# A change to a kernel

A Trainium2 kernel in Tile. Each change is traced through the code before it is run; then its result is given, and at the end why.

## The inputs

From the reference program:

~~~python
D_MODEL = 1024
BATCH = 1
SEQ = 256
DEPTH = 1
HEAD_DIM = 64
SCALE = HEAD_DIM ** -0.5
EPS = 1e-6
NEG = -1e30
DIL_PAIRS = ((128, 1), (512, 4), (2048, 16))
N_DIL_GROUPS = len(DIL_PAIRS)
HEADS_A = 8
WIDTH_A = N_DIL_GROUPS * HEADS_A * HEAD_DIM
OUT_A = HEADS_A * HEAD_DIM
ROT_DIM_A = HEAD_DIM // 4
THETA_PARTIAL = 500000.0
HEADS_B_Q = 8
HEADS_B_KV = 2
WIDTH_B_Q = HEADS_B_Q * HEAD_DIM
WIDTH_B_KV = HEADS_B_KV * HEAD_DIM
OUT_B = WIDTH_B_Q
Q_BLOCK = 128
GRID_W = 64
THETA_AXIAL = 10000.0
N_BRANCHES = 2
IN_COLS = 3 * WIDTH_A + WIDTH_B_Q + 2 * WIDTH_B_KV + N_BRANCHES * D_MODEL
N_EXPERTS = 32
TOP_K = 4
D_FF = 1024
SWIGLU_LIMIT = 7.0
SWIGLU_ALPHA = 1.702
EXPERT_BLOCK = 128
DEPTH_2 = 2
N_MIXERS = 3
GDN_DK = 128
GDN_DV = 128
GDN_HEADS = D_MODEL // GDN_DK
GDN_CONV = 4
GDN_CHUNK = 64
GDN_QK = GDN_HEADS * GDN_DK
GDN_V = GDN_HEADS * GDN_DV
GDN_IN = 2 * GDN_QK + 2 * GDN_V + 2 * GDN_HEADS
MOBA_DH = 128
MOBA_HEADS = D_MODEL // MOBA_DH
MOBA_BLOCK = 256
def setup_inputs(seed=0):
    out = dict(first_inputs(seed))
    for name, value in second_inputs(seed + 1).items():
        if name != "x":
            out[name + "_2"] = value
    return out
def setup_inputs(seed=0):
    import zlib
    import numpy as np
    out = dict(_drawn_inputs(seed))
    spreads = {}
    factors = {'qn_a': 3.053,
     'kn_a': 5.092,
     'qn_b': 3.459,
     'b_gate_up': 4.705,
     'b_down': 5.343,
     'a_norm_g_2': 22.807}
    for name, (base, spread) in spreads.items():
        noise = np.random.default_rng([zlib.crc32(name.encode()), seed]).standard_normal(out[name].shape)
        drawn = base * np.exp(spread * noise) if base else spread * noise
        out[name] = jnp.asarray(drawn.astype(out[name].dtype))
    for name, factor in factors.items():
        out[name] = (out[name] * factor).astype(out[name].dtype)
    return out
~~~

## The kernel

This version passes the check below. Parts that the changes do not touch are left out, as marked.

~~~python
import math
from contextlib import ExitStack
import numpy as np
import concourse.bass as bass
import concourse.tile as tile
from concourse import mybir
from concourse.bass import ds
from concourse._compat import with_exitstack
F32 = mybir.dt.float32
F32R = mybir.dt.float32r
I32 = mybir.dt.int32
U32 = mybir.dt.uint32
AF = mybir.ActivationFunctionType
OP = mybir.AluOpType
AX = mybir.AxisListType
D = 1024
S = 256
NE = 32
NEG = -1e30
RING = 8
ALPHA = (2 * 2) ** 0.25
def bcast(ap, n):
    return bass.AP(tensor=ap.tensor, offset=ap.offset, ap=[[0, n]] + [list(x) for x in ap.ap])
class Ring:
    def __init__(self, nc, pool, plan, depth):
        self.nc, self.pool, self.plan, self.depth = nc, pool, plan, depth
        self.tiles, self.at, self.freed = [], 0, 0
    def _load(self):
        i = len(self.tiles)
        if i >= len(self.plan):
            return
        shape, parts = self.plan[i]
        t = self.pool.tile([128, 2048], F32, name="ring")
        n = int(np.prod(shape))
        v = t[:, :n]
        if len(shape) == 2:
            v = v.rearrange("p (a b) -> p a b", a=shape[0])
        elif len(shape) == 3:
            v = v.rearrange("p (a b c) -> p a b c", a=shape[0], b=shape[1])
        for dst, src in parts:
            self.nc.sync.dma_start(dst(v), src)
        self.tiles.append(v)
    def prime(self):
        while len(self.tiles) < min(self.depth, len(self.plan)):
            self._load()
    def get(self):
        v = self.tiles[self.at]
        self.tiles[self.at] = None if False else v
        self.at += 1
        return v
    def free(self):
        self.freed += 1
        self._load()
@with_exitstack
def kernel_body(ctx: ExitStack, tc: tile.TileContext, a, out, dbg=None):
# ... lines 56 to 58 left out
    P = nc.NUM_PARTITIONS
    cst = ctx.enter_context(tc.tile_pool(name="cst", bufs=1))
    ringp = ctx.enter_context(tc.tile_pool(name="ringp", bufs=RING))
    split = ctx.enter_context(tc.tile_pool(name="split", bufs=3))
    psum = ctx.enter_context(tc.tile_pool(name="psum", bufs=2, space=bass.MemoryType.PSUM))
    plan = []
    same = lambda v: v
    def cols(w, k0, nk, c0, n):
        return w[k0 * 128:(k0 + nk) * 128, c0:c0 + n].rearrange("(k p) c -> p k c", p=128)
    w_in = a["w_in"]
    def plan_cols(w, c0, n=512, nk=8, per=4):
        for k in range(0, nk, per):
            plan.append(((per, n), [(same, cols(w, k, per, c0, n))]))
    plan_cols(w_in, 4608)
    plan_cols(w_in, 5120, 256, 8, 8)
    for hp in range(4):
        for g in range(3):
            for k in range(0, 8, 4):
                plan.append(((4, 384), [(same, cols(w_in, k, 4, (hp * 3 + g) * 384, 384))]))
    plan_cols(w_in, 5376)
    plan_cols(w_in, 5376 + 512)
# ... lines 80 to 96 left out
    ZG = ((Z0 + 672, 368), (Z0, 336), (Z0 + 336, 336))
# ... lines 98 to 105 left out
    def plan_ffn(i):
        w13, w2 = a["f_w13"][i], a["f_w2"][i]
        for j in range(11):
            plan_cols(w13, j * 256, 256, 8, 8)
            plan_cols(w13, 2816 + j * 256, 256, 8, 8)
        plan_cols(w2, 0, 1024, 22, 2)
# ... lines 112 to 118 left out
    ring = Ring(nc, ringp, plan, RING)
    def const(name, shape, src, eng=nc.scalar):
        t = cst.tile(shape, F32, name=name)
        eng.dma_start(t, src)
        return t
    b1 = ctx.enter_context(ExitStack())
    res = b1.enter_context(tc.tile_pool(name="res1", bufs=1))
    wk = b1.enter_context(tc.tile_pool(name="wk1", bufs=2))
    xp = wk.tile([128, 2, D], F32, name="big8", bufs=1)
# ... lines 128 to 131 left out
    maskA = res.tile([128, 2, 512], F32)
    nc.scalar.dma_start(maskA, a["c_mask_a"].rearrange("(t p) k -> p t k", p=128))
    rope_a = res.tile([128, 2, 3, 16], F32)
    nc.scalar.dma_start(rope_a[:, :, 0:2, :], a["c_rope_a"].rearrange("(t p) (c d) -> p t c d", p=128, c=2))
    rope_b = res.tile([128, 2, 2, 64], F32)
    nc.scalar.dma_start(rope_b, a["c_rope_b"].rearrange("(t p) (c d) -> p t c d", p=128, c=2))
    gqk_a = res.tile([128, 2, 3, 64], F32)
    nc.scalar.dma_start(gqk_a[:, 0], bcast(a["qn_a"], 128))
    nc.scalar.dma_start(gqk_a[:, 1], bcast(a["kn_a"], 128))
    gqk_b = res.tile([128, 2, 64], F32)
# ... lines 142 to 145 left out
    ones = cst.tile([128, 128], F32)
# ... lines 147 to 151 left out
    mhalf = cst.tile([128, 32], F32)
    nc.gpsimd.memset(mhalf, -0.5)
    def rsqrt(dst, src, scale, eps):
        n = dst.shape[-1]
        nc.gpsimd.tensor_scalar(dst, src, scale, eps, op0=OP.mult, op1=OP.add)
        nc.gpsimd.tensor_tensor(dst, dst, mhalf[:, :n], op=OP.pow)
    def f32(ap):
        return ap.bitcast(F32)
    class Halves:
        def __init__(self, n_tiles, unit, ahead=2):
            self.left, self.unit, self.ahead = n_tiles, unit, ahead
            self.q, self.cur, self.pos = [], None, 0
        def _emit(self):
# ... lines 165 to 172 left out
            wh = split.tile([128, 1024], F32R, name="wh")
            wl = split.tile([128, 1024], F32R, name="wl")
# ... lines 175 to 187 left out
        def get(self):
            while len(self.q) <= self.ahead and self._emit():
                pass
            return self.q.pop(0)
    def dense_tok(ps, xh, xl, hv, nk, n, unit, k0=0, first=True, last=True):
        for k in range(nk):
            if k % unit == 0:
                wh, wl = hv.get()
            for t in range(2):
                hs = xh[:, k0 + k, t * 128:(t + 1) * 128]
                ls = xl[:, k0 + k, t * 128:(t + 1) * 128]
                u = k % unit
                o = ps[:, t, :n]
                nc.tensor.matmul(o, hs, wh[:, u], start=first and k == 0, stop=False)
                nc.tensor.matmul(o, hs, wl[:, u], start=False, stop=False)
                nc.tensor.matmul(o, ls, wh[:, u], start=False, stop=last and k == nk - 1)
    def transposed(dst_fn, src, nd, evac):
        for k in range(0, nd, 2):
            pt = psum.tile([128, 2, 256], F32, name="tp")
            for kk in range(2):
                for t in range(2):
                    nc.tensor.transpose(pt[:, kk, t * 128:(t + 1) * 128],
                                        src[:, t, (k + kk) * 128:(k + kk + 1) * 128], ident)
            evac(k, pt)
    ss = wk.tile([128, 24], F32, name="ss")
    sq = wk.tile([128, 2, 512], F32, name="sq", bufs=1)
    hT_h = res.tile([128, 8, S], F32R)
    hT_l = res.tile([128, 8, S], F32R)
    rs = wk.tile([128, 24], F32, name="rs")
# ... lines 217 to 222 left out
    def evac_h(k, pt):
        for kk in range(2):
            nc.scalar.activation(hT_h[:, k + kk], pt[:, kk], AF.Copy, scale=g_mix[:, k + kk:k + kk + 1])
            nc.vector.scalar_tensor_tensor(hT_l[:, k + kk], pt[:, kk], g_mix[:, k + kk:k + kk + 1],
                                           f32(hT_h[:, k + kk]), op0=OP.mult, op1=OP.subtract)
    transposed(None, hx, 8, evac_h)
    def qk_a(ps, which, dstT):
        q = wk.tile([128, 2, 6, 64], F32, name="qn")
        gain = gqk_a[:, which, :, None, :].to_broadcast([128, 3, 2, 64])
        n = 384
        sqt = wk.tile([128, 2, 512], F32, name="sq", bufs=1)
        nc.scalar.activation(sqt[:, :, :n], ps[:, :, :n], AF.Square)
        s_ = wk.tile([128, 24], F32, name="ss")
        r_ = wk.tile([128, 24], F32, name="rs")
# ... lines 237 to 245 left out
        tmp = wk.tile([128, 2, 6, 16], F32, name="rtmp")
# ... lines 247 to 252 left out
        for g0, ng in ((0, 2), (2, 1)):
            pt = psum.tile([128, 2, 256], F32, name="tp")
# ... lines 255 to 259 left out
    def qk_b(ps, which, dstT, nh):
        q = wk.tile([128, 2, 8, 64], F32, name="tmp4")[:, :, :nh]
        n, nb = nh * 64, nh // 2
        sqt = wk.tile([128, 2, 512], F32, name="sq", bufs=1)
        nc.scalar.activation(sqt[:, :, :n], ps[:, :, :n], AF.Square)
        s_ = wk.tile([128, 24], F32, name="ss")
        r_ = wk.tile([128, 24], F32, name="rs")
# ... lines 267 to 275 left out
        tmp = wk.tile([128, 2, 8, 64], F32, name="tmp4")[:, :, :nh]
# ... lines 277 to 285 left out
        for b0 in range(0, nb, 2):
            pt = psum.tile([128, 2, 256], F32, name="tp")
# ... lines 288 to 293 left out
    oA_h = res.tile([128, 4, S], F32R)
    oA_l = res.tile([128, 4, S], F32R)
    oB_h = res.tile([128, 4, S], F32R)
    oB_l = res.tile([128, 4, S], F32R)
    QA, KA, VA = {}, {}, {}
    def att_a(hp):
        q, k, v = QA[hp], KA[hp], VA[hp]
        Pm, PT = {}, {}
        def scores(h, t):
            sc = psum.tile([128, 512], F32, name="sc")
# ... lines 304 to 309 left out
            pm = wk.tile([128, 512], F32, name="pm", bufs=4)
            mx = wk.tile([128, 4], F32, name="mx", bufs=4)
# ... lines 312 to 318 left out
        def flip(h):
            pt = wk.tile([128, 8, 128], F32, name="pt")
            for half in range(2):
                tp = psum.tile([128, 4, 128], F32, name="tp")
# ... lines 323 to 331 left out
        def pv(h, o):
            pt = PT[h]
            oo = o[64 * h:64 * h + 64]
            vs = lambda g, t: v[:, t, g, 64 * h:64 * h + 64]
            pq = pt.rearrange("p (b t) k -> p b (t k)", t=2)
            nc.tensor.matmul(oo, vs(0, 0), pq[:, 0], start=True, stop=False, skip_group_check=True)
            nc.tensor.matmul(oo, vs(0, 1), pq[:, 1], start=False, stop=False, skip_group_check=True)
            for g in (1, 2):
                for t in range(2):
                    nc.tensor.matmul(oo[:, t * 128:(t + 1) * 128], vs(g, t), pt[:, 2 + 2 * g + t],
                                     start=False, stop=(g == 2), skip_group_check=True)
# ... lines 343 to 348 left out
        o = psum.tile([128, 256], F32, name="sc")
# ... lines 350 to 353 left out
    def att_b(b):
        Pm, PT = {}, {}
        def scores(x):
            sc = psum.tile([128, 2, 256], F32, name="sc")
# ... lines 358 to 360 left out
            pm = wk.tile([128, 2, 256], F32, name="pm", bufs=4)
            mx = wk.tile([128, 8], F32, name="mxb", bufs=4)
# ... lines 363 to 371 left out
        def flip(x):
            tp = psum.tile([128, 2, 256], F32, name="tp")
            for kt in range(2):
                for t in range(2):
                    nc.tensor.transpose(tp[:, kt, t * 128:(t + 1) * 128], Pm[x][:, t, kt * 128:(kt + 1) * 128], ident)
            pt = wk.tile([128, 8, 128], F32, name="pt")[:, :4].rearrange("p (a b) c -> p a (b c)", a=2)
            nc.vector.tensor_copy(pt, tp)
            PT[x] = pt
# ... lines 380 to 383 left out
        o = psum.tile([128, 256], F32, name="sc")
# ... lines 385 to 390 left out
    qB = res.tile([128, 4, S], F32)
    kB = res.tile([128, 1, S], F32)
    vB = res.tile([128, 2, 128], F32)
    ps = psum.tile([128, 2, 512], F32, name="mm")
    dense_tok(ps, hT_h, hT_l, Halves(2, 2), 8, 512, 2)
    qk_b(ps, 0, qB, 8)
    ps = psum.tile([128, 2, 512], F32, name="mm")
# ... lines 398 to 401 left out
    for hp in range(4):
        QA[hp] = wk.tile([128, 3, S], F32, name="qa")
        KA[hp] = wk.tile([128, 3, S], F32, name="ka")
        VA[hp] = wk.tile([128, 2, 3, 128], F32, name="va")
        for g in range(3):
            ps = psum.tile([128, 2, 512], F32, name="mm")
# ... lines 408 to 414 left out
    gb = wk.tile([128, 2, D], F32, name="big8", bufs=1)
    nc.gpsimd.dma_start(gb.rearrange("p a b -> p (a b)"), bcast(a["b_gate"], 128))
    acc = cst.tile([128, 2, D], F32)
    merged = acc
    sig = {}
    def gates(br):
        hv = Halves(4, 2)
        for c in range(2):
            ps = psum.tile([128, 2, 512], F32, name="mm")
            dense_tok(ps, hT_h, hT_l, hv, 8, 512, 2)
            sig[c] = wk.tile([128, 2, 512], F32, name="tmp4")
            nc.vector.tensor_tensor(sig[c], ps, gb[:, br, None, c * 512:(c + 1) * 512].to_broadcast([128, 2, 512]),
                                    op=OP.add)
            nc.scalar.activation(sig[c], sig[c], AF.Sigmoid)
    def branch(br, oh, ol):
        hv = Halves(2, 2)
        for c in range(2):
            ps = psum.tile([128, 2, 512], F32, name="mm")
            dense_tok(ps, oh, ol, hv, 4, 512, 2)
            m = merged[:, :, c * 512:(c + 1) * 512]
            if br == 0:
                nc.vector.tensor_tensor(m, ps, sig[c], op=OP.mult)
            else:
                nc.vector.tensor_tensor(sig[c], ps, sig[c], op=OP.mult)
                nc.vector.tensor_tensor(m, m, sig[c], op=OP.add)
# ... lines 440 to 444 left out
    def evac_m(k, pt):
        for kk in range(2):
            nat = pt[:, kk].rearrange("p (r j i) -> p i j r", r=4, j=4)
            v = lambda t: t[:, k + kk].rearrange("p (i j r) -> p i j r", j=4, r=4)
            nc.scalar.activation(v(mT_h), nat, AF.Copy)
            nc.vector.tensor_tensor(v(mT_l), nat, v(f32(mT_h)), op=OP.subtract)
    transposed(None, merged, 8, evac_m)
    xn = wk.tile([128, 2, D], F32, name="big8", bufs=1)
    nc.scalar.dma_start(xn, a["x"].rearrange("(t p) d -> p t d", p=128))
    hv = Halves(4, 2)
    for c in range(2):
        ps = psum.tile([128, 2, 512], F32, name="mm")
# ... lines 457 to 464 left out
    mres = b2.enter_context(tc.tile_pool(name="mres", bufs=1))
    mp = b2.enter_context(tc.tile_pool(name="mp", bufs=2))
    g_ffn_row = mres.tile([128, D], F32)
    nc.gpsimd.dma_start(g_ffn_row, bcast(a["norm_ffn_row"], 128))
    bgu = mres.tile([128, NE * 16], F32)
    nc.gpsimd.dma_start(bgu, a["b_gate_up"])
    b_down = mres.tile([NE, D], F32)
    nc.gpsimd.dma_start(b_down, a["b_down"])
    x1T = mp.tile([128, 8, S], F32, name="big8", bufs=1)
    def evac_x1(k, pt):
        nc.scalar.activation(x1T[:, k:k + 2], pt, AF.Copy)
    transposed(None, acc, 8, evac_x1)
    lp = psum.tile([128, 2, NE], F32, name="sc")
# ... lines 478 to 480 left out
    ssm = mres.tile([128, 2], F32)
    rsm = mres.tile([128, 2], F32)
    sqm = mp.tile([128, 2, 512], F32, name="ysb")
# ... lines 484 to 486 left out
    lg = mres.tile([128, 2, NE], F32)
    mx8 = mres.tile([128, 2, 8], F32)
    ix8 = mres.tile([128, 2, 8], U32)
    ixf = mres.tile([128, 2, 8], F32)
# ... lines 491 to 495 left out
    oh = mres.tile([128, 2, 4, NE], F32)
# ... lines 497 to 499 left out
    sel = mres.tile([128, 2, NE], F32)
    nc.vector.tensor_reduce(sel, oh.rearrange("p t j e -> p t e j"), axis=AX.X, op=OP.add)
    rkp = psum.tile([128, 3, NE], F32, name="sc")
# ... lines 503 to 507 left out
    rk = mres.tile([128, 2, NE], F32)
    nc.vector.scalar_tensor_tensor(rk, rkp[:, :2], 1.0, sel, op0=OP.add, op1=OP.mult)
    nc.vector.tensor_scalar(rk, rk, -1.0, None, op0=OP.add)
    cmax = mres.tile([128, 1], F32)
    cmaxi = mres.tile([128, 1], I32)
    nc.vector.tensor_reduce(cmax, rkp[:, 2], axis=AX.X, op=OP.max)
    nc.vector.tensor_copy(cmaxi, cmax)
    g4 = mres.tile([128, 2, 4], F32)
    gsum = mres.tile([128, 4], F32)
# ... lines 517 to 521 left out
    gm = mres.tile([128, 2, NE], F32)
# ... lines 523 to 525 left out
    h2 = mp.tile([128, 2, D], F32, name="big8", bufs=1)
    h2_h = mres.tile([128, 2, D], F32R)
    h2_l = mres.tile([128, 2, D], F32R)
# ... lines 529 to 532 left out
    gmT = mres.tile([NE, S], F32)
    tp = psum.tile([128, 2, 128], F32, name="tp")
# ... lines 535 to 537 left out
    for t in range(2):
        for n in range(2):
            o = psum.tile([128, 512], F32, name="tp")
# ... lines 541 to 543 left out
    def gather(rks, n, xe):
        ps = mp.tile([128, 2, n, 64], F32R, name="psel%d" % n)
# ... lines 546 to 549 left out
        for k in range(0, 8, 2):
            tp = psum.tile([128, 2, 256], F32, name="tp")
# ... lines 552 to 558 left out
    def gate_up(x, wt, bias):
        ps = psum.tile([128, 2, 512], F32, name="mm")
# ... lines 561 to 567 left out
        gu = mp.tile([128, 2, 512], F32, name="gu")
        act = mp.tile([128, 8, 64], F32, name="act", bufs=3)
        for n in range(2):
            nc.scalar.activation(gu[:, n], ps[:, n], AF.Copy)
            tp = psum.tile([128, 4, 128], F32, name="tp")
            for j in range(4):
                nc.tensor.transpose(tp[:, j], gu[:, n, j * 128:(j + 1) * 128], ident)
            g = mp.tile([128, 4, 64], F32, name="g")
            u = mp.tile([128, 4, 64], F32, name="u")
            sg = mp.tile([128, 4, 64], F32, name="sg")
# ... lines 578 to 586 left out
    def combine(y, rks, gms, rows):
        g = mp.tile([128, 2, 128], F32, name="gsel")
# ... lines 589 to 592 left out
        tp = psum.tile([128, 2, 128], F32, name="tp")
        for t in range(2):
            nc.tensor.transpose(tp[:rows, t], g[:, t, :rows], ident)
        gT = mp.tile([128, 2, 128], F32, name="gT")
        nc.vector.tensor_copy(gT[:rows], tp[:rows])
        for t in range(2):
            for n in range(2):
                o = psum.tile([128, 512], F32, name="sc")
# ... lines 601 to 604 left out
    with tc.If(most > 64):
        with tc.For_i(0, NE, 1) as e:
            rke = mp.tile([128, 2, 1], F32, name="rke", bufs=1)
            gme = mp.tile([128, 2, 1], F32, name="gme", bufs=1)
            be = mp.tile([128, 16], F32, name="be", bufs=1)
# ... lines 610 to 612 left out
            for w in range(1, 4):
                rkw = mp.tile([128, 2, 1], F32, name="rkw")
                nc.vector.tensor_scalar(rkw, rke, -64.0 * w, None, op0=OP.add)
                xe = mp.tile([128, 8, 64], F32, name="xe1", bufs=1)
                gather(lambda t: rkw[:, t], 1, xe)
                def wt(k):
                    if k is None:
                        return None
                    w_ = mp.tile([128, 2048], F32, name="big8", bufs=1)
                    nc.sync.dma_start(w_, a["w_gate_up"][ds(e, 1), k * 128:(k + 1) * 128, :]
                                      .rearrange("a p f -> p (a f)"))
                    return w_
                act = gate_up(lambda k: xe[:, k], wt, be)
                ps = psum.tile([128, 2, 512], F32, name="mm")
                for k in range(8):
                    w_ = mp.tile([128, 2048], F32, name="big8", bufs=1)
# ... lines 629 to 633 left out
                y = mp.tile([128, 2, 512], F32, name="ysb")
                nc.scalar.activation(y[:64], ps[:64], AF.Copy)
                combine(y, lambda t, h: rkw[:, t], lambda t, h: gme[:, t], 64)
    def free_ring(k):
        if k is None:
            ring.free()
            return None
        return ring.get()
    for e in range(0, NE, 2):
        if e % 4 == 0:
            xe = mp.tile([128, 8, 256], F32, name="xe")
# ... lines 645 to 649 left out
        ps = psum.tile([128, 2, 512], F32, name="mm")
# ... lines 651 to 660 left out
        y = mp.tile([128, 2, 512], F32, name="ysb")
# ... lines 662 to 667 left out
    r2 = ctx.enter_context(tc.tile_pool(name="r2", bufs=1))
    xT_h = r2.tile([128, 8, S], F32R)
    xT_l = r2.tile([128, 8, S], F32R)
    res_t = acc
    lncol = r2.tile([128, 4, 2, 8], F32)
    nc.gpsimd.dma_start(lncol, a["c_ln_cols"].rearrange("p (l c k) -> p l c k", l=4, c=2))
    def evac_plain(k, pt):
        nc.scalar.activation(xT_h[:, k:k + 2], pt, AF.Copy)
        nc.vector.tensor_tensor(xT_l[:, k:k + 2], pt, f32(xT_h[:, k:k + 2]), op=OP.subtract)
    transposed(None, res_t, 8, evac_plain)
    def dense_feat(ps, hv, nf, unit, k):
        wh, wl = hv.get()
        for u in range(unit):
            for f in range(nf):
                c = slice(f * 128, (f + 1) * 128)
                o = ps[:, f]
                first = k + u == 0 and f % 2 == 0
                nc.tensor.matmul(o, wh[:, u, c], xT_h[:, k + u], start=first, stop=False, skip_group_check=True)
                nc.tensor.matmul(o, wl[:, u, c], xT_h[:, k + u], start=False, stop=False, skip_group_check=True)
                nc.tensor.matmul(o, wh[:, u, c], xT_l[:, k + u], start=False, stop=k + u == 7, skip_group_check=True)
    def layer_norm(ln, pool, want_T=True):
        x = res_t
        gb = pool.tile([128, 2048], F32, name="lnrow", bufs=1)
        nc.gpsimd.dma_start(gb, bcast(a["c_ln_rows"][ln], 128))
        gb = gb.rearrange("p (a b) -> p a b", a=2)
        st = pool.tile([128, 2, 2, 6], F32, name="bnst")
        mv = pool.tile([128, 2, 2], F32, name="bnmv")
        rstd = pool.tile([128, 2], F32, name="lnrs")
# ... lines 696 to 702 left out
        if want_T:
            def evac(k, pt):
                for kk in range(2):
                    gc_, bc_ = lncol[:, ln, 0, k + kk:k + kk + 1], lncol[:, ln, 1, k + kk:k + kk + 1]
                    full = pool.tile([128, S], F32, name="lnfull")
                    nc.scalar.activation(xT_h[:, k + kk], pt[:, kk], AF.Identity, scale=gc_, bias=bc_)
                    nc.vector.tensor_scalar(full, pt[:, kk], gc_, bc_, op0=OP.mult, op1=OP.add)
                    nc.vector.tensor_tensor(xT_l[:, k + kk], full, f32(xT_h[:, k + kk]), op=OP.subtract)
# ... lines 711 to 714 left out
    def out_proj(oh, ol):
        hv = Halves(4, 2)
        for c in range(2):
            ps = psum.tile([128, 2, 512], F32, name="mm")
            dense_tok(ps, oh, ol, hv, 8, 512, 2)
            s_ = slice(c * 512, (c + 1) * 512)
            nc.vector.scalar_tensor_tensor(res_t[:, :, s_], res_t[:, :, s_], ALPHA, ps, op0=OP.mult, op1=OP.add)
    def ffn(i, ln, last):
        with tc.tile_pool(name="ff1_%d" % i, bufs=1) as fr, tc.tile_pool(name="ff2_%d" % i, bufs=2) as fw:
            aT_h = fr.tile([128, 22, S], F32R)
            aT_l = fr.tile([128, 22, S], F32R)
            hv = Halves(22, 4)
            for j in range(11):
                ps = psum.tile([128, 2, 2, 256], F32, name="mm")
# ... lines 729 to 731 left out
                s_ = fw.tile([128, 2, 256], F32, name="silu")
# ... lines 733 to 737 left out
            pss = [psum.tile([128, 2, 512], F32, name="mm") for _ in range(2)]
# ... lines 739 to 753 left out
    def gdn():
        with tc.tile_pool(name="gd1", bufs=1) as gr, tc.tile_pool(name="gd2", bufs=2) as gw:
            conv = gr.tile([128, 8, 3, 4], F32)
            nc.gpsimd.dma_start(conv, a["a_conv"].rearrange("p (h f j) -> p h f j", h=8, f=3))
            dtb = gr.tile([128, 8], F32)
            nc.gpsimd.dma_start(dtb, bcast(a["a_dt_bias"], 128))
            alog = gr.tile([128, 8], F32)
            nc.gpsimd.dma_start(alog, bcast(a["a_a_log"], 128))
            ng = gr.tile([128, 1], F32)
            nc.gpsimd.dma_start(ng, a["a_norm_g"])
            cmask = gr.tile([128, 128], F32)
            nc.gpsimd.dma_start(cmask, a["c_causal"])
            upper = gr.tile([128, 128], F32)
            nc.gpsimd.dma_start(upper, a["c_upper"])
            lev = gr.tile([128, 7, 128], F32)
            nc.gpsimd.dma_start(lev, a["c_levels"].rearrange("p (l c) -> p l c", l=7))
            O = gr.tile([128, 2, D], F32)
            ba = gr.tile([128, 2, 16], F32)
            def zproj(groups, ba=None):
                hv = Halves(2 * len(groups), 2)
                for i, (c0, n) in enumerate(groups):
                    ps = psum.tile([128, 2, 512], F32, name="mm")
                    dense_tok(ps, xT_h, xT_l, hv, 8, n, 2)
                    nz = min(n, Z0 + D - c0)
                    if ba is not None:
                        nc.vector.tensor_copy(ba, ps[:, :, nz:n])
                    z = gr.tile([128, 2, 352], F32, name="z%d" % (0 if ba is not None else 1))[:, :, :nz]
                    nc.scalar.activation(z, ps[:, :, :nz], AF.Silu)
                    yield c0 - Z0, z
            z0 = next(zproj(ZG[:1], ba))
            sm = lambda nm: gr.tile([128, 2, 8], F32, name=nm)
            beta, x_, ax, e_, u_, d_, i0, g_ = [sm("gs%d" % i) for i in range(8)]
            bl, al = ba[:, :, 0:8], ba[:, :, 8:16]
            V = nc.vector
# ... lines 788 to 805 left out
            gp = psum.tile([128, 3, 8], F32, name="sc")
# ... lines 807 to 809 left out
            gc_ = gr.tile([128, 3, 8], F32)
            V.tensor_copy(gc_, gp)
            eg1 = gr.tile([128, 8], F32)
            kd0 = gr.tile([128, 8], F32)
# ... lines 814 to 816 left out
            dT = gr.tile([128, 8, 2, 128], F32)
            egR = gr.tile([128, 8, 128], F32)
            for t in range(2):
                for h0 in (0, 4):
                    rp = psum.tile([128, 4, 128], F32, name="sc")
                    for h in range(4):
                        nc.tensor.matmul(rp[:, h], g_[:, t, h0 + h:h0 + h + 1].to_broadcast([128, 128]), upper,
                                         start=True, stop=True)
                    for h in range(4):
# ... lines 826 to 831 left out
            cs = [slice(0, 128), slice(128, 256)]
            T4 = [(hh, t) for hh in range(2) for t in range(2)]
            def project(p):
                qkv = gw.tile([128, 2048], F32, name="big")[:, :1536].rearrange("p (a b c) -> p a b c", a=2, b=3)
                for hh in range(2):
                    h = 2 * p + hh
                    ps = psum.tile([128, 4, 256], F32, name="mm")
                    for k in range(0, 8, 2):
                        dense_feat(ps, hv, 3, 2, k)
                    for f in range(3):
                        w_ = lambda j: conv[:, h, f, j:j + 1]
                        nc.scalar.activation(qkv[:, hh, f], ps[:, f], AF.Copy, scale=w_(3))
                        for sft in range(1, 4):
                            V.scalar_tensor_tensor(qkv[:, hh, f, sft:], ps[:, f, :S - sft], w_(3 - sft),
                                                   qkv[:, hh, f, sft:], op0=OP.mult, op1=OP.add)
                    nc.scalar.activation(qkv[:, hh], qkv[:, hh], AF.Silu)
                return qkv
            def chunks(p, qkv):
                hs = slice(2 * p, 2 * p + 2)
                ssq = gw.tile([128, 2, 2, 2], F32, name="ssq")
                rr = gw.tile([128, 2, 2, 2], F32, name="rr")
                flat = lambda x: x.rearrange("p a b c -> p (a b c)")
                tpq = []
                for hh in range(2):
                    tq = psum.tile([128, 2, 2, 128], F32, name="tp")
                    tpq.append(tq)
                    for i in range(2):
                        for t in range(2):
                            nc.tensor.transpose(tq[:, i, t], qkv[:, hh, i, cs[t]], ident)
                    for i in range(2):
                        for t in range(2):
                            sq_ = gw.tile([128, 128], F32, name="gsq")
                            nc.scalar.activation(sq_, tq[:, i, t], AF.Square, accum_out=ssq[:, hh, i, t:t + 1])
                    rsqrt(rr[:, hh].rearrange("p a b -> p (a b)"), ssq[:, hh].rearrange("p a b -> p (a b)"), 1.0, 1e-6)
                rq, rk_ = rr[:, :, 0], rr[:, :, 1]
                cb = gw.tile([128, 2, 2], F32, name="cb")
                ck = gw.tile([128, 2, 2], F32, name="ck")
                cq = gw.tile([128, 2, 2, 2], F32, name="cq")
                V.tensor_tensor(cb, rk_, beta[:, :, hs].rearrange("p t h -> p h t"), op=OP.mult)
                V.tensor_tensor(ck[:, :, 0], rk_[:, :, 0], kd0[:, hs], op=OP.mult)
                V.scalar_tensor_tensor(ck[:, :, 1], cb[:, :, 1], -1.0, eg1[:, hs], op0=OP.mult, op1=OP.mult)
                V.tensor_scalar(cq[:, 0], rq, 128.0 ** -0.5, None, op0=OP.mult)
                V.tensor_tensor(cq[:, 1], cq[:, 0], cq[:, 0], op=OP.mult)
                kf = gw.tile([128, 2, 2, 128], F32, name="kf")
                vb = gw.tile([128, 2, 2, 128], F32, name="vb")
                for hh, t in T4:
                    nc.scalar.activation(kf[:, hh, t], tpq[hh][:, 1, t], AF.Copy, scale=ck[:, hh, t:t + 1])
                tpv = psum.tile([128, 2, 2, 128], F32, name="tp")
                for hh, t in T4:
                    nc.tensor.transpose(tpv[:, hh, t], qkv[:, hh, 2, cs[t]], ident)
                V.tensor_tensor(vb, tpv, beta[:, :, hs].rearrange("p t h -> p h t")[:, :, :, None]
                                .to_broadcast([128, 2, 2, 128]), op=OP.mult)
                rp = psum.tile([128, 2, 2, 128], F32, name="sc")
                for hh, t in T4:
                    nc.tensor.matmul(rp[:, hh, t], cb[:, hh, t:t + 1].to_broadcast([128, 128]), ident,
                                     start=True, stop=True)
                dTp = dT[:, hs]
                t1 = gw.tile([128, 2, 2, 128], F32, name="BT")
                V.tensor_tensor(t1, rp, dTp, op=OP.mult)
                LT = gw.tile([128, 2, 2, 128], F32, name="LT")
                AT = gw.tile([128, 2, 2, 128], F32, name="AT")
                for i, dst in ((1, LT), (0, AT)):
                    kk_ = psum.tile([128, 2, 2, 128], F32, name="sc")
                    for hh, t in T4:
                        nc.tensor.matmul(kk_[:, hh, t], qkv[:, hh, 1, cs[t]], qkv[:, hh, i, cs[t]],
                                         start=True, stop=True)
                    for hh, t in T4:
                        V.scalar_tensor_tensor(dst[:, hh, t], kk_[:, hh, t], rr[:, hh, 1, t:t + 1],
                                               (t1 if i else dTp)[:, hh, t], op0=OP.mult, op1=OP.mult)
                W = gw.tile([128, 4, 128], F32, name="W")
                L4 = LT.rearrange("p a b c -> p (a b) c")
                lv = lambda l: lev[:, l, None, :].to_broadcast([128, 4, 128])
                V.tensor_tensor(W, L4, lv(0), op=OP.mult)
                V.tensor_tensor(W, ident[:, None, :].to_broadcast([128, 4, 128]), W, op=OP.subtract)
                for l in range(1, 7):
                    tx = psum.tile([128, 4, 128], F32, name="tp")
                    for i in range(4):
                        nc.tensor.transpose(tx[:, i], W[:, i], ident)
                    X = gw.tile([128, 4, 128], F32, name="X")
                    nc.scalar.activation(X, tx, AF.Copy)
                    pb = psum.tile([128, 4, 128], F32, name="sc")
                    for i in range(4):
                        nc.tensor.matmul(pb[:, i], L4[:, i], X[:, i], start=True, stop=True)
                    BT = gw.tile([128, 4, 128], F32, name="BT")
                    V.tensor_tensor(BT, pb, lv(l), op=OP.mult)
                    pz = psum.tile([128, 4, 128], F32, name="sc")
                    for i in range(4):
                        nc.tensor.matmul(pz[:, i], BT[:, i], W[:, i], start=True, stop=True)
                    V.tensor_tensor(W, W, pz, op=OP.subtract)
                qd = gw.tile([128, 2, 128], F32, name="qd")
                V.tensor_tensor(qd, qkv[:, :, 0, 128:], egR[:, hs], op=OP.mult)
                pw = psum.tile([128, 4, 128], F32, name="sc")
                uw = gw.tile([128, 4, 128], F32, name="X")
                for hh in range(2):
                    nc.tensor.matmul(pw[:, hh], W[:, 2 * hh], vb[:, hh, 0], start=True, stop=True)
                for hh in range(2):
                    nc.tensor.matmul(pw[:, 2 + hh], kf[:, hh, 1], W[:, 2 * hh + 1], start=True, stop=True)
                nc.scalar.activation(uw, pw, AF.Copy)
                p1 = psum.tile([128, 4, 128], F32, name="sc")
                sv = gw.tile([128, 4, 128], F32, name="BT")
                for hh in range(2):
                    nc.tensor.matmul(p1[:, hh], kf[:, hh, 0], uw[:, hh], start=True, stop=True)
                V.tensor_copy(sv[:, :2], p1[:, :2])
                for hh in range(2):
                    nc.tensor.matmul(p1[:, 2 + hh], W[:, 2 * hh + 1], vb[:, hh, 1], start=True, stop=False)
                    nc.tensor.matmul(p1[:, 2 + hh], uw[:, 2 + hh], sv[:, hh], start=False, stop=True)
                V.tensor_copy(sv[:, 2:], p1[:, 2:])
                po = psum.tile([128, 2, 2, 128], F32, name="sc")
                for hh in range(2):
                    nc.tensor.matmul(po[:, hh, 0], AT[:, hh, 0], uw[:, hh], start=True, stop=True)
                    nc.tensor.matmul(po[:, hh, 1], qd[:, hh], sv[:, hh], start=True, stop=False)
                    nc.tensor.matmul(po[:, hh, 1], AT[:, hh, 1], sv[:, 2 + hh], start=False, stop=True)
                sso = gw.tile([128, 2, 2], F32, name="sso")
                ro = gw.tile([128, 2, 2], F32, name="ro")
                for hh, t in T4:
                    sq_ = gw.tile([128, 128], F32, name="gsq")
                    nc.scalar.activation(sq_, po[:, hh, t], AF.Square, accum_out=sso[:, hh, t:t + 1])
                V.tensor_tensor(sso, sso, cq[:, 1], op=OP.mult)
                rsqrt(ro.rearrange("p a b -> p (a b)"), sso.rearrange("p a b -> p (a b)"), 1.0 / 128, 1e-6)
                V.tensor_tensor(ro, ro, cq[:, 0], op=OP.mult)
                for hh, t in T4:
                    h = 2 * p + hh
                    nc.scalar.activation(O[:, t, h * 128:(h + 1) * 128], po[:, hh, t], AF.Copy,
                                         scale=ro[:, hh, t:t + 1])
            for p in range(4):
                chunks(p, project(p))
            zg = zproj(ZG[1:])
            for c0, z in (z0, next(zg), next(zg)):
                c = slice(c0, c0 + z.shape[2])
                V.tensor_tensor(O[:, :, c], O[:, :, c], z, op=OP.mult)
            oT_h = gw.tile([128, 8, S], F32R, name="big")
            oT_l = gw.tile([128, 8, S], F32R, name="big")
            for h in range(8):
                to = psum.tile([128, 2, 128], F32, name="tp")
                for t in range(2):
                    nc.tensor.transpose(to[:, t], O[:, t, h * 128:(h + 1) * 128], ident)
                tof = to.rearrange("p a b -> p (a b)")
                nc.scalar.activation(oT_h[:, h], tof, AF.Copy, scale=ng)
                V.scalar_tensor_tensor(oT_l[:, h], tof, ng, f32(oT_h[:, h]), op0=OP.mult, op1=OP.subtract)
            out_proj(oT_h, oT_l)
            layer_norm(0, gw)
    def moba():
        with tc.tile_pool(name="mo1", bufs=1) as gr, tc.tile_pool(name="mo2", bufs=2) as gw:
            rope = gr.tile([128, 2, 2, 32], F32)
            nc.gpsimd.dma_start(rope, a["c_rope_m"].rearrange("(t p) (c d) -> p t c d", p=128, c=2))
            cmask = gr.tile([128, 256], F32)
            nc.gpsimd.memset(cmask[:, :128], 0.0)
            nc.gpsimd.dma_start(cmask[:, 128:], a["c_causal_q"])
            oT_h = gr.tile([128, 8, S], F32R)
            oT_l = gr.tile([128, 8, S], F32R)
            sc_ = 128.0 ** -0.5
            V = nc.vector
            hv = Halves(12, 2)
            for half in range(2):
                T = {}
                for i in range(2):
                    ps = psum.tile([128, 2, 512], F32, name="mm")
                    dense_tok(ps, xT_h, xT_l, hv, 8, 512, 2)
                    q = gw.tile([128, 2, 4, 128], F32, name="q")
                    nc.scalar.activation(q.rearrange("p t h d -> p t (h d)"), ps, AF.Copy)
                    tmp = gw.tile([128, 2, 4, 32], F32, name="rt")
                    rb = lambda c, lo, hi: rope[:, :, c, None, lo:hi].to_broadcast([128, 2, 4, hi - lo])
                    V.tensor_tensor(tmp[..., :16], q[..., 16:32], rb(1, 0, 16), op=OP.mult)
                    V.tensor_tensor(tmp[..., 16:], q[..., :16], rb(1, 16, 32), op=OP.mult)
                    V.tensor_tensor(q[..., :32], q[..., :32], rb(0, 0, 32), op=OP.mult)
                    V.tensor_tensor(q[..., :32], q[..., :32], tmp, op=OP.add)
                    T[i] = gw.tile([128, 4, S], F32, name="qT%d" % i)
                    for h in range(0, 4, 2):
                        tp = psum.tile([128, 2, 256], F32, name="tp")
# ... lines 1001 to 1004 left out
                ps = psum.tile([128, 2, 512], F32, name="mm")
                dense_tok(ps, xT_h, xT_l, hv, 8, 512, 2)
                v = gw.tile([128, 2, 4, 128], F32, name="v")
                nc.scalar.activation(v.rearrange("p t h d -> p t (h d)"), ps, AF.Copy)
                for h in range(4):
                    sp = psum.tile([128, 2, 256], F32, name="sc")
                    pm = gw.tile([128, 2, 256], F32, name="pm", bufs=3)
                    mx = gw.tile([128, 8], F32, name="mx", bufs=3)
# ... lines 1013 to 1027 left out
                    tp = psum.tile([128, 3, 128], F32, name="tp")
# ... lines 1029 to 1031 left out
                    pt = gw.tile([128, 3, 128], F32, name="pt", bufs=3)
                    V.tensor_copy(pt, tp)
                    o = psum.tile([128, 256], F32, name="sc")
# ... lines 1035 to 1048 left out
def host_layouts(inputs):
    f = np.float32
    A = {k: np.asarray(v) for k, v in inputs.items()}
# ... lines 1052 to 1086 left out
    def angles(pos, half, theta):
        inv = f(theta) ** (-(np.arange(half, dtype=f) / f(half)))
        ang = pos.astype(f)[:, None] * inv[None, :].astype(f)
        return np.cos(ang).astype(f), np.sin(ang).astype(f)
# ... lines 1091 to 1120 left out
_OUT = (S, D)
def kernel(**inputs):
# ... lines 1123 to 1127 left out
    for name, arr in host_layouts(inputs).items():
        arrays[f"in_{name}_dram"] = arr
        aps[name] = nc.dram_tensor(f"in_{name}_dram", arr.shape, mybir.dt.from_np(arr.dtype),
                                   kind="ExternalInput").ap()
    out = nc.dram_tensor("out_0_dram", _OUT, F32, kind="ExternalOutput").ap()
# ... lines 1133 to 1137 left out
~~~

## The check

Each version is built for the chip and then run in the instruction-level simulator with its race detector on. The run must end, and the outputs must be finite and agree with the reference within bounds. A version can fail by a data race, a semaphore race, a deadlock, NaN or inf, wrong values, a read of memory that it has not written, or a refusal by the build. The simulator fills memory that was never written with NaN and refuses most reads of bytes that still belong to an earlier tile. Tile gives a tile its slot at its first write; tiles of one tag take their slots in the order in which the code first writes them, while other ready work may be reordered; a deadlock over slots is found when the kernel is built.

## Change 1, to the kernel above

~~~diff
--- before.py
+++ after.py
@@ -51,6 +51,10 @@
     def free(self):
         self.freed += 1
         self._load()
+def lockstep(*gens):
+    gens = list(gens)
+    while gens:
+        gens = [g for g in gens if next(g, 0) is None]
 @with_exitstack
 def kernel_body(ctx: ExitStack, tc: tile.TileContext, a, out, dbg=None):
     nc = tc.nc
@@ -848,11 +852,12 @@
                 return qkv
             def chunks(p, qkv):
                 hs = slice(2 * p, 2 * p + 2)
-                ssq = gw.tile([128, 2, 2, 2], F32, name="ssq")
-                rr = gw.tile([128, 2, 2, 2], F32, name="rr")
+                ssq = gw.tile([128, 2, 2, 2], F32, name="ssq%d" % (p % 2), bufs=1)
+                rr = gw.tile([128, 2, 2, 2], F32, name="rr%d" % (p % 2), bufs=1)
                 flat = lambda x: x.rearrange("p a b c -> p (a b c)")
                 tpq = []
                 for hh in range(2):
+                    yield
                     tq = psum.tile([128, 2, 2, 128], F32, name="tp")
                     tpq.append(tq)
                     for i in range(2):
@@ -864,33 +869,36 @@
                             nc.scalar.activation(sq_, tq[:, i, t], AF.Square, accum_out=ssq[:, hh, i, t:t + 1])
                     rsqrt(rr[:, hh].rearrange("p a b -> p (a b)"), ssq[:, hh].rearrange("p a b -> p (a b)"), 1.0, 1e-6)
                 rq, rk_ = rr[:, :, 0], rr[:, :, 1]
-                cb = gw.tile([128, 2, 2], F32, name="cb")
-                ck = gw.tile([128, 2, 2], F32, name="ck")
-                cq = gw.tile([128, 2, 2, 2], F32, name="cq")
+                cb = gw.tile([128, 2, 2], F32, name="cb%d" % (p % 2), bufs=1)
+                ck = gw.tile([128, 2, 2], F32, name="ck%d" % (p % 2), bufs=1)
+                cq = gw.tile([128, 2, 2, 2], F32, name="cq%d" % (p % 2), bufs=1)
                 V.tensor_tensor(cb, rk_, beta[:, :, hs].rearrange("p t h -> p h t"), op=OP.mult)
                 V.tensor_tensor(ck[:, :, 0], rk_[:, :, 0], kd0[:, hs], op=OP.mult)
                 V.scalar_tensor_tensor(ck[:, :, 1], cb[:, :, 1], -1.0, eg1[:, hs], op0=OP.mult, op1=OP.mult)
                 V.tensor_scalar(cq[:, 0], rq, 128.0 ** -0.5, None, op0=OP.mult)
                 V.tensor_tensor(cq[:, 1], cq[:, 0], cq[:, 0], op=OP.mult)
-                kf = gw.tile([128, 2, 2, 128], F32, name="kf")
-                vb = gw.tile([128, 2, 2, 128], F32, name="vb")
+                kf = gw.tile([128, 2, 2, 128], F32, name="kf%d" % (p % 2), bufs=1)
+                vb = gw.tile([128, 2, 2, 128], F32, name="vb%d" % (p % 2), bufs=1)
                 for hh, t in T4:
                     nc.scalar.activation(kf[:, hh, t], tpq[hh][:, 1, t], AF.Copy, scale=ck[:, hh, t:t + 1])
+                yield
                 tpv = psum.tile([128, 2, 2, 128], F32, name="tp")
                 for hh, t in T4:
                     nc.tensor.transpose(tpv[:, hh, t], qkv[:, hh, 2, cs[t]], ident)
                 V.tensor_tensor(vb, tpv, beta[:, :, hs].rearrange("p t h -> p h t")[:, :, :, None]
                                 .to_broadcast([128, 2, 2, 128]), op=OP.mult)
+                yield
                 rp = psum.tile([128, 2, 2, 128], F32, name="sc")
                 for hh, t in T4:
                     nc.tensor.matmul(rp[:, hh, t], cb[:, hh, t:t + 1].to_broadcast([128, 128]), ident,
                                      start=True, stop=True)
                 dTp = dT[:, hs]
-                t1 = gw.tile([128, 2, 2, 128], F32, name="BT")
+                t1 = gw.tile([128, 2, 2, 128], F32, name="BT%d" % (p % 2), bufs=1)
                 V.tensor_tensor(t1, rp, dTp, op=OP.mult)
-                LT = gw.tile([128, 2, 2, 128], F32, name="LT")
-                AT = gw.tile([128, 2, 2, 128], F32, name="AT")
+                LT = gw.tile([128, 2, 2, 128], F32, name="LT%d" % (p % 2), bufs=1)
+                AT = gw.tile([128, 2, 2, 128], F32, name="AT%d" % (p % 2), bufs=1)
                 for i, dst in ((1, LT), (0, AT)):
+                    yield
                     kk_ = psum.tile([128, 2, 2, 128], F32, name="sc")
                     for hh, t in T4:
                         nc.tensor.matmul(kk_[:, hh, t], qkv[:, hh, 1, cs[t]], qkv[:, hh, i, cs[t]],
@@ -898,37 +906,42 @@
                     for hh, t in T4:
                         V.scalar_tensor_tensor(dst[:, hh, t], kk_[:, hh, t], rr[:, hh, 1, t:t + 1],
                                                (t1 if i else dTp)[:, hh, t], op0=OP.mult, op1=OP.mult)
-                W = gw.tile([128, 4, 128], F32, name="W")
+                W = gw.tile([128, 4, 128], F32, name="W%d" % (p % 2), bufs=1)
                 L4 = LT.rearrange("p a b c -> p (a b) c")
                 lv = lambda l: lev[:, l, None, :].to_broadcast([128, 4, 128])
                 V.tensor_tensor(W, L4, lv(0), op=OP.mult)
                 V.tensor_tensor(W, ident[:, None, :].to_broadcast([128, 4, 128]), W, op=OP.subtract)
                 for l in range(1, 7):
+                    yield
                     tx = psum.tile([128, 4, 128], F32, name="tp")
                     for i in range(4):
                         nc.tensor.transpose(tx[:, i], W[:, i], ident)
-                    X = gw.tile([128, 4, 128], F32, name="X")
+                    X = gw.tile([128, 4, 128], F32, name="X%d" % (p % 2), bufs=1)
                     nc.scalar.activation(X, tx, AF.Copy)
+                    yield
                     pb = psum.tile([128, 4, 128], F32, name="sc")
                     for i in range(4):
                         nc.tensor.matmul(pb[:, i], L4[:, i], X[:, i], start=True, stop=True)
-                    BT = gw.tile([128, 4, 128], F32, name="BT")
+                    BT = gw.tile([128, 4, 128], F32, name="BT%d" % (p % 2), bufs=1)
                     V.tensor_tensor(BT, pb, lv(l), op=OP.mult)
+                    yield
                     pz = psum.tile([128, 4, 128], F32, name="sc")
                     for i in range(4):
                         nc.tensor.matmul(pz[:, i], BT[:, i], W[:, i], start=True, stop=True)
                     V.tensor_tensor(W, W, pz, op=OP.subtract)
-                qd = gw.tile([128, 2, 128], F32, name="qd")
+                qd = gw.tile([128, 2, 128], F32, name="qd%d" % (p % 2), bufs=1)
                 V.tensor_tensor(qd, qkv[:, :, 0, 128:], egR[:, hs], op=OP.mult)
+                yield
                 pw = psum.tile([128, 4, 128], F32, name="sc")
-                uw = gw.tile([128, 4, 128], F32, name="X")
+                uw = gw.tile([128, 4, 128], F32, name="X%d" % (p % 2), bufs=1)
                 for hh in range(2):
                     nc.tensor.matmul(pw[:, hh], W[:, 2 * hh], vb[:, hh, 0], start=True, stop=True)
                 for hh in range(2):
                     nc.tensor.matmul(pw[:, 2 + hh], kf[:, hh, 1], W[:, 2 * hh + 1], start=True, stop=True)
                 nc.scalar.activation(uw, pw, AF.Copy)
+                yield
                 p1 = psum.tile([128, 4, 128], F32, name="sc")
-                sv = gw.tile([128, 4, 128], F32, name="BT")
+                sv = gw.tile([128, 4, 128], F32, name="BT%d" % (p % 2), bufs=1)
                 for hh in range(2):
                     nc.tensor.matmul(p1[:, hh], kf[:, hh, 0], uw[:, hh], start=True, stop=True)
                 V.tensor_copy(sv[:, :2], p1[:, :2])
@@ -936,13 +949,14 @@
                     nc.tensor.matmul(p1[:, 2 + hh], W[:, 2 * hh + 1], vb[:, hh, 1], start=True, stop=False)
                     nc.tensor.matmul(p1[:, 2 + hh], uw[:, 2 + hh], sv[:, hh], start=False, stop=True)
                 V.tensor_copy(sv[:, 2:], p1[:, 2:])
+                yield
                 po = psum.tile([128, 2, 2, 128], F32, name="sc")
                 for hh in range(2):
                     nc.tensor.matmul(po[:, hh, 0], AT[:, hh, 0], uw[:, hh], start=True, stop=True)
                     nc.tensor.matmul(po[:, hh, 1], qd[:, hh], sv[:, hh], start=True, stop=False)
                     nc.tensor.matmul(po[:, hh, 1], AT[:, hh, 1], sv[:, 2 + hh], start=False, stop=True)
-                sso = gw.tile([128, 2, 2], F32, name="sso")
-                ro = gw.tile([128, 2, 2], F32, name="ro")
+                sso = gw.tile([128, 2, 2], F32, name="sso%d" % (p % 2), bufs=1)
+                ro = gw.tile([128, 2, 2], F32, name="ro%d" % (p % 2), bufs=1)
                 for hh, t in T4:
                     sq_ = gw.tile([128, 128], F32, name="gsq")
                     nc.scalar.activation(sq_, po[:, hh, t], AF.Square, accum_out=sso[:, hh, t:t + 1])
@@ -953,8 +967,10 @@
                     h = 2 * p + hh
                     nc.scalar.activation(O[:, t, h * 128:(h + 1) * 128], po[:, hh, t], AF.Copy,
                                          scale=ro[:, hh, t:t + 1])
-            for p in range(4):
-                chunks(p, project(p))
+            pj = [project(0), project(1)]
+            lockstep(chunks(0, pj[0]), chunks(1, pj[1]))
+            pj = [project(2), project(3)]
+            lockstep(chunks(2, pj[0]), chunks(3, pj[1]))
             zg = zproj(ZG[1:])
             for c0, z in (z0, next(zg), next(zg)):
                 c = slice(c0, c0 + z.shape[2])
~~~

### Trace

1. The diff, hunk by hunk.
   - A host function `lockstep` is added. It resumes each generator in turn and keeps those whose `next(g, 0)` gives None.
   - `chunks` becomes a generator. `ssq` and `rr` become per-parity tags (`ssq0`/`ssq1`, `rr0`/`rr1`) with `bufs=1`, and a `yield` goes at the top of each `hh` trip, before `tq`, PSUM tag `tp`.
   - `cb`, `ck`, `cq`, `kf`, `vb`, `BT`, `LT` and `AT` get parity tags with `bufs=1`. Yields go before `tpv` (`tp`), `rp` (`sc`) and each `kk_` (`sc`).
   - `W`, `X`, `BT`, `qd`, `uw` (tag `X`) and `sv` (tag `BT`) get parity tags. Yields go before `tx` (`tp`), `pb`, `pz`, `pw`, `p1` and `po` (`sc`).
   - `sso` and `ro` get parity tags.
   - The driver loop becomes two pairs: project 0 and 1, run their chunks in lockstep, then the same for 2 and 3.

2. `lockstep` by hand. A bare `yield` gives None, so the generator stays. An exhausted one gives the default 0, and `0 is None` is false, so it is dropped. Both generators have the same number of yields: 2 in the `hh` loop, 1 before `tpv`, 1 before `rp`, 2 in the `kk_` loop, 18 in the six levels, and 3 for `pw`, `p1` and `po`. Both reach their ends in the same round, and no body is skipped. The emitted instruction set is complete.

3. SBUF space. Each renamed tag had two slots from the pool's `bufs=2`. Now two tags have one slot each, of the same shape. `X` and `BT` also split two slots into one plus one. `gsq` and `big` are untouched. The growth is nil.

4. Does one slot per parity break a chain inside a generator? For `BT0`, `t1` is last read by the `i = 1` pass of the `kk_` loop, and the level-1 `BT` is written after that. Each level's `BT` is last read by that level's `pz` matmuls, before the next level's `BT` is written. `sv` follows level 6. `uw` takes `X0` after the last `pb` has read `X`. No new tile on these tags needs data from a tile it displaces while that older tile still has a reader depending on it. For `kf0` and `vb0`, pair 2 writes them only after pair 0's matmuls on `kf` and `vb`, which come from the earlier `lockstep` call. These tags close without a cycle.

5. `qkv` on tag `big`, two slots. `project(0)` and `project(1)` fill both. `project(2)` needs chunk 0's readers done; the last of them is `V.tensor_tensor(qd, qkv[:, :, 0, 128:], ...)`, emitted in the first `lockstep`. `project(3)` likewise waits on chunk 1. `oT_h` and `oT_l` follow pair 2. `project` writes only `mm` in PSUM, and its readers are its own activations and vector operations. These waits point backwards, provided the first `lockstep` can finish.

6. PSUM tags. The pool has `bufs=2`, and neither `tp` nor `sc` states another count in the changed code. Each `tq` is `[128, 2, 2, 128]` F32, or 2048 bytes per partition, so one bank. `tp` therefore holds two live tiles at a time. The yields change the order of first writes on this tag, so the question is which `tp` tiles stay alive together.

7. Order of first writes on `tp`, first pair. Call the generators G0 (p = 0) and G1 (p = 1).
   - Round 1: G0 stops at the `yield` of `hh = 0`, and so does G1. Nothing has been written on `tp`.
   - Round 2: G0 emits `tq` for hh 0, here A0, with its four transposes, the Square activations and the rsqrt of `rr[:, 0]`, then stops at the `yield` of `hh = 1`. G1 does the same with B0.
   - Round 3: G0 emits `tq` for hh 1, here A1, then its norms, `cb`, `ck`, `cq` and the four `kf` activations. G1 emits B1 and the same tail.

   The order is A0, B0, A1, B1. Before the change it was A0, A1 and then `tpv`, so two slots were enough for the pair of `tq` tiles.

8. When is A0 released? Its last reader is `nc.scalar.activation(kf[:, hh, t], tpq[hh][:, 1, t], AF.Copy, scale=ck[:, hh, t:t + 1])` at `hh = 0`. The Square readers finish earlier, but this one keeps the tile alive.

9. Could that reader run before A1 has a slot? For t = 0 it needs `ck[:, 0, 0]`, written by `V.tensor_tensor(ck[:, :, 0], rk_[:, :, 0], kd0[:, hs], op=OP.mult)`. That one instruction spans both `hh` and reads `rr[:, :, 1]` for hh 0 and hh 1. For t = 1, `ck[:, :, 1]` reads `cb[:, :, 1]`, and `cb` is likewise computed from all of `rk_`. The hh 1 part of `rr` comes from `rsqrt(rr[:, hh]...)` at hh 1, whose source `ssq[:, 1]` is filled by the Square activations over A1. So A0's last reader depends on data from A1, whose transposes must first have written a slot.

10. Does B0 help? It is released by G1's `kf` activation at `hh = 0`, which by the same lines needs `rr1` for hh 1 and therefore B1. B1 is after A1 in the `tp` order and has no free slot of its own. With the slots held by A0 and B0:
    - A1 waits for A0 or B0;
    - A0 waits for A1, through `ssq`, `rr` and `ck`;
    - B0 waits for B1, which waits for a slot.

    The cycle is closed.

11. Can reordering of ready work escape it? Tiles of one tag are first written in code order, so B0's first write precedes A1's, and A1 cannot slip ahead of it. Both slots are free for A0 and B0, whose inputs `qkv` come from `project(0)` and `project(1)`, already emitted. Any `tp` tile from earlier code is released by its own readers and adds no third slot. The cycle does not depend on timing.

12. Remaining places, briefly. `sc` tiles in the lockstep part are each consumed within the segment that writes them: `rp` by `t1`, `kk_` by `dst`, `pb` by `BT`, `pz` by `W`, `pw` by `uw`, `po` by the `O` activations. `p1` is read in halves, but both reads are inside its own segment. `tpv` and `tx` are likewise consumed before or at the next yield. Only `tq` lives across a yield. The new tile names are all written before they are read, and the operand forms are unchanged.

13. Weighing. The only fault found is the pair of `tq` tiles that stay alive across the `yield` while the other generator takes the second `tp` slot. It occurs on every schedule, in the first pair, and is met while slots are allotted, before any value could be wrong. The forecast is a deadlock over the `tp` slots, found when the kernel is built.

Verdict before the run: it deadlocks (chance of passing: 3 in 100).

### Result

The version deadlocked.

~~~text
DeadlockException: Deadlock detected!
Tile tp_8109 (needed by I-8110, InstMatmult from kernel.py::865) is waiting for a slot of tag 'tp' (without tag= or offset=, a tile's tag is its name) of pool 'psum' (bufs=2); all of that tag's slots are held by tp_8079, tp_8094.
Tile big_8567 (needed by I-8661, InstActivation from kernel.py::847) is waiting for a slot of tag 'big' (without tag= or offset=, a tile's tag is its name) of pool 'gd2' (bufs=2); all of that tag's slots are held by big_7639, big_7862.
Tile mm_8781 (needed by I-8786, InstMatmult from kernel.py::689) is waiting for a slot of tag 'mm' (without tag= or offset=, a tile's tag is its name) of pool 'psum' (bufs=2); all of that tag's slots are held by mm_8568, mm_8674.
Tile wh_8804 (needed by I-8806, InstActivation from kernel.py::183) is waiting for a slot of tag 'wh' (without tag= or offset=, a tile's tag is its name) of pool 'split' (bufs=3); all of that tag's slots are held by wh_8721, wh_8743, wh_8782.
Tile ring_8808 (needed by I-8809, InstDMACopy from kernel.py::41) is waiting for a slot of tag 'ring' (without tag= or offset=, a tile's tag is its name) of pool 'ringp' (bufs=8); all of that tag's slots are held by ring_7890, ring_7936, ring_7996, ring_8042, ring_8595, ring_8641, ring_8701, ring_8747.
If the tiles on a line above must be live at the same time, raise bufs= for their tag or give some of them another tag.
  line 1149, in kernel: with _tile.TileContext(nc) as tc:
~~~

## Trying a fix

Step 10 found this fault. On the `tp` line, tp_8079 is A0, tp_8094 is B0 and tp_8109, refused to I-8110 at line 865, is A1. The `yield` inside the `hh` loop must go above it, so each generator emits its `tq` pair and the `kf` readers together.

~~~diff
--- before.py
+++ after.py
@@ -857,6 +857,6 @@
                 flat = lambda x: x.rearrange("p a b c -> p (a b c)")
                 tpq = []
+                yield
                 for hh in range(2):
-                    yield
                     tq = psum.tile([128, 2, 2, 128], F32, name="tp")
                     tpq.append(tq)
~~~

The order on `tp` becomes A0, A1, B0, B1, and every `kf` reader of A0 and A1 is emitted before B0. Two slots suffice. Both generators lose one yield, so the rounds still match, and no tile size or count changes. The other lines of the message wait downstream of the first. The risk is a second fault in the interleaved `sc` or parity tags that this one hid, but their readers all precede the next claim. Chance of passing: 94 in 100.

The patched version passed the check.

The run confirms that keeping each `tq` pair in one segment frees `tp`, with no further fault behind it that the check finds; the patched version was not run on a chip. For the check, the patch cures the fault. It gives up one interleaving point between the generators. "The `yield` inside the `hh` loop must go above it" is too strong: copying the half that `kf` needs to SBUF in each `hh` segment would also release `tq`.

## Why change 1 failed

The rule: a tag's tiles take slots in code order of first write, and a slot held by a tile is free only after that tile's last use. Before the change one chunk's two `tq` tiles took both slots back to back, and their `kf` readers came before any other `tp` tile was claimed, which sufficed.

On a chip. The build stops while the instructions are being ordered, so no program exists and nothing reaches a chip.

The trace in hindsight. Steps 7 to 10 decided it.

Step 12's "Only `tq` lives across a yield" holds for PSUM tiles, which is what the argument used; read without that limit it is false, since SBUF tiles such as `kf`, `LT` and `W` also live across yields.

The result bears out step 11: reordering found no escape. Step 5's backward waits on `big` appear in the message only as a stall behind the first pair. The patched version passed with those waits unchanged, so they hid no second fault. The decision rested on printed lines.

To carry over. When two generators are interleaved over a shared tag, list the tiles alive across each yield and check whether any tile's last reader depends on a later tile of the same tag, directly or through waits on other tags. If so, count the slots for both generators together.
